# A change to a kernel

A Trainium2 kernel in raw Bass. Each change is traced through the code before it is run; then its result is given, and at the end why.

## The inputs

From the reference program:

~~~python
D_MODEL = 1024
BATCH = 1
SEQ = 512
DEPTH = 1
D_MIX = D_MODEL
HEAD_DIM = 64
ATTN_WIDTH = D_MIX // 2
CONV_WIDTH = D_MIX - ATTN_WIDTH
N_HEADS = ATTN_WIDTH // HEAD_DIM
N_KV_HEADS = 2
GQA_GROUP = N_HEADS // N_KV_HEADS
KV_WIDTH = N_KV_HEADS * HEAD_DIM
N_CONV_GROUPS = CONV_WIDTH // HEAD_DIM
WINDOW = 128
CONV_K = 3
IN_WIDTH = ATTN_WIDTH + 2 * KV_WIDTH + 3 * CONV_WIDTH
N_KEYS = 128
N_EXPERTS = N_KEYS * N_KEYS
PEER_HEADS = 8
PEER_TOPK = 16
D_KEY = 256
D_HALF = D_KEY // 2
PEER_CHUNK = 128
EPS = 1e-6
NEG = -1e30
DEPTH_2 = 2
N_MIXERS = 2
MLA_HEADS = 8
MLA_Q_LORA = 256
MLA_KV_LORA = 256
MLA_NOPE = 128
MLA_ROPE = 64
MLA_V = 128
ROPE_THETA = 10000.0
Q_BLOCK = 128
HGRN_HEADS = 8
HGRN_DK = D_MODEL // HGRN_HEADS
HGRN_DV = D_MODEL // HGRN_HEADS
HGRN_CHUNK = 64
D_FF = ((8 * D_MODEL // 3 + 255) // 256) * 256
D_PLE = 256
LN_EPS = 1e-5
RMS_EPS = 1e-6
DEEPNORM_ALPHA = (2 * DEPTH_2) ** 0.25
DEEPNORM_BETA = (8 * DEPTH_2) ** -0.25
_drawn_inputs = setup_inputs
def setup_inputs(seed=0):
    out = dict(first_inputs(seed))
    for name, value in second_inputs(seed + 1).items():
        if name != "x":
            out[name + "_2"] = value
    return out
def setup_inputs(seed=0):
    import zlib
    import numpy as np
    out = dict(_drawn_inputs(seed))
    spreads = {}
    factors = {'norm1_g': 3.454,
     'b_in': 3.007,
     'attn_sinks': 8.0,
     'attn_out_g': 5.021,
     'conv_out_g': 5.349,
     'b_out': 4.044,
     'norm2_g': 4.016,
     'final_g': 3.237,
     'mla_q_norm_2': 8.0,
     'mla_kv_norm_2': 8.0,
     'hgrn_lb_logits_2': 8.0,
     'hgrn_out_norm_2': 5.839}
    for name, (base, spread) in spreads.items():
        noise = np.random.default_rng([zlib.crc32(name.encode()), seed]).standard_normal(out[name].shape)
        drawn = base * np.exp(spread * noise) if base else spread * noise
        out[name] = __import__('jax').numpy.asarray(drawn.astype(out[name].dtype))
    for name, factor in factors.items():
        out[name] = (out[name] * factor).astype(out[name].dtype)
    return out
~~~

## The kernel

This version passes the check below. Parts that the changes do not touch are left out, as marked.

~~~python
import numpy as np
import concourse.bass as bass
from concourse import mybir
from contextlib import ExitStack
F32 = mybir.dt.float32
F32R = mybir.dt.float32r
U32 = mybir.dt.uint32
I32 = mybir.dt.int32
ALU = mybir.AluOpType
ACT = mybir.ActivationFunctionType
AX = mybir.AxisListType.X
PLANES = 74
# ... lines 13 to 15 left out
KC = D // P
TB = T // P
RING = 4
# ... lines 19 to 35 left out
PARTS = [("w_in", 18), ("w_v", 1), ("w_out", 8), ("w_query", 16), ("keys", 2), ("up", NKEY), ("down", NKEY)]
PARTS += [("dqkv", 6), ("uq", 4), ("uv", 2), ("uk", 2), ("w_o", 8)]
for _i in range(2):
    if _i:
        PARTS += [("hgrn_in", 16), ("hgrn_v", 8), ("hgrn_gate", 8), ("hgrn_o", 8)]
    PARTS += [(f"ffn_in{_i}", 2 * FF), (f"ffn_down{_i}", 24), (f"ple_proj{_i}", 2), (f"ple_gate{_i}", 8)]
FIRST = {}
# ... lines 43 to 46 left out
PRODUCTS = [("w_in", 19), ("w_out", 8), ("w_query", 16), ("keys", 16), ("up", NKEY)]
PRODUCTS += [("dqkv", 6), ("uq", 16), ("uv", 8), ("uk", 8), ("w_o", 8), ("ffn_in0", 2 * FF), ("ffn_down0", 8),
             ("ple_proj0", 8), ("ple_gate0", 8), ("hgrn_in", 32), ("hgrn_o", 8), ("ffn_in1", 2 * FF),
             ("ffn_down1", 8), ("ple_proj1", 8), ("ple_gate1", 8)]
PROD = {}
_p = 0
for _name, _n in PRODUCTS:
    PROD[_name] = _p
# ... lines 55 to 58 left out
EASED = {}
for _name, _at in (("uv", 0), ("hgrn_in", 16)):
    for _q in range(2):
        EASED[PROD[_name] + _at + 8 + _q] = 2 + PROD[_name] + _at + (PROD[_name] + _at + _q) % 2 + 1
# ... lines 63 to 68 left out
SPLITS = [("norm1", 8), ("mix", 8), ("norm2", 8), ("x_mla", 8), ("cq", 2), ("ckv", 2), ("o_mla", 8), ("mix0", 8),
          ("ff0", FF), ("p0", 2), ("ffn0", 8), ("x_hgrn", 8), ("o_hgrn", 8), ("mix1", 8), ("ff1", FF), ("p1", 2),
# ... lines 71 to 76 left out
PARTS_AT = dict(mixed=(32, 36), norm1=(0, 8), mix=(0, 8), norm2=(0, 8), x_mla=(0, 8),
                cq=(32, 36), ckv=(34, 38),
                o_mla=(24, 32), mix0=(0, 8), ff0=(22, 44), ffn0=(22, 30), p0=(16, 18), x_hgrn=(0, 8),
# ... lines 80 to 93 left out
def build(nc, stream, ada_w, x_in, params, positions, ple_in, out, gate_map, gelu_map):
    with ExitStack() as ctx:
# ... lines 96 to 139 left out
        tiles_started = sem("tiles_started")
        product_ready = sem("product_ready")
# ... lines 142 to 190 left out
        sums_ready = sem("sums_ready")
# ... lines 192 to 199 left out
        cum_ready = sem("cum_ready")
        decay_in = sem("decay_in")
        decay_ready = sem("decay_ready")
        khat_ready = sem("khat_ready")
        kt_ready = sem("kt_ready")
        kt_taken = sem("kt_taken")
        gap_ready = sem("gap_ready")
        gap_exp = sem("gap_exp")
        level_ready = sem("level_ready")
        pair_ready = sem("pair_ready")
        masked_ready = sem("masked_ready")
        intra_ready = sem("intra_ready")
        intra_taken = sem("intra_taken")
        inter_ready = sem("inter_ready")
        delta_ready = sem("delta_ready")
        inter_added = sem("inter_added")
        state_ready = sem("state_ready")
        gated_ready = sem("gated_ready")
        stored = sem("stored")
        block = ctx.enter_context(nc.Block())
        def col(name, j=0, n=1):
            return par[:, COL[name] + j:COL[name] + j + n]
        def plane(i):
            return A[:, i, :]
        class Steps:
            def __init__(self, eng, s):
                self.eng, self.sem, self.n = eng, s, 0
            def do(self, ins):
                ins.then_inc(self.sem, 1)
                self.n += 1
                return self.n
            def wait(self, n=None):
                self.eng.wait_ge(self.sem, self.n if n is None else n)
        SHIFT1, SCALE1, GATE1, SHIFT2, SCALE2, GATE2 = range(0, 48, 8)
        def ada_col(part, j=0, n=1):
            return ada[:, part + j:part + j + n]
        ADA_FIRST, ADA_RING, ADA_ROWS = 24, 0, (56, 58)
        ADA_BANKS = ((7, 1), (6, 5))
        def ada_group(g):
            first = ADA_FIRST + 8 * g if g < 4 else ADA_RING + 8 * ((g - 4) % 3)
            view = A[:, first:first + 8, :].rearrange("p (k a) t -> p k (a t)", a=2)
            return (view, ada_loaded[g], 16) if g < 4 else (view, ada_loaded[(g - 4) % 3], 32 + 16 * ((g - 4) // 3))
        def ada_row(part):
            return A[0:1, ADA_ROWS[part % 2]:ADA_ROWS[part % 2] + 2, :]
        GS1, LB, OMLB = 0, 8, 16
        TMPH = 16
        PQ, PKD, PB_, PCG, PU, PV = 24, 28, 30, 34, 38, 42
        ATT, Z, MIX, VT = 43, 47, 52, 68
        PROBS, PT = (60, 62), (64, 66)
        zv = A[:, Z:Z + 5, :].rearrange("p a t -> p (a t)")[:, 0:4 * (T + 2)].rearrange("p (c t) -> p c t", c=4)
        STAGE = 16
        SCORES = 48
        GELU = 72
        UR, GR = 16, 24
        gate_ring = A[:, GR:GR + 8, :].rearrange("p (h x) t -> p h (x t)", h=2)\
            .rearrange("p h (b n) -> p h b n", b=TB)
        accf = A[:, 64:72, :].rearrange("p a t -> p (a t)")
        staging = A[:, STAGE:STAGE + 32, :].rearrange("p a t -> p (a t)").rearrange("p (i t) -> p i t", i=NKEY)
        turned = accf[:, 2048:2048 + 4 * P].rearrange("p (a t) -> p a t", a=4)
        hot2, hot1 = (hots[:, a, :].rearrange("p (s i) -> p s i", s=4) for a in range(2))
        routed = accf[:, 1664:2048].rearrange("p (a t) -> p a t", a=3)
        DOWN, COS, SIN, ANG, POS, CQN, CKN, QN, QR, QS, KN, VM, OM = 16, 64, 65, 66, 71, 27, 29, 40, 48, 52, 56, 0, 8
        MPROBS, MPT = (64, 66), (68, 70)
        TMPO, CENTER, SG, UU, TMPD, TMPG, TMPP, PRAW = 40, 56, 16, 18, 0, 40, 48, 66
        HQ, HLF, HK, HV, HGT, HG, HKH, HKT, HO, HM, HE, HMASK = 16, 24, 32, 40, 48, 56, 64, 8, 64, 72, 0, 4
        STATES = [A[:, first:first + 2, :].rearrange("p a t -> p (a t)").rearrange("p (h e) -> p h e", h=HEADS)
                  for first in (6, 4)]
        def hi(name, j):
            return parts[name][0][:, j, :]
        def lo(name, j):
            return parts[name][1][:, j, :]
        NORM = {}
        NORM.update(norm1=(68, 72), heads=(68, 16), norm2=(68, 72), final=(68, 72),
                    cq=(68, 72), ckv=(68, 73), mix0=(68, 72), ffn0=(68, 72), hgrn=(0, 16), mix1=(68, 72),
                    ffn1=(68, 72))
        AFTER = {"mix0": "mla", "ffn0": "ffn0", "mix1": "hgrn", "ffn1": "ffn1"}
        eps_col = {1e-6: eps[:, 0:1], 1e-5: eps[:, 1:2]}
        def sm(unit, c, n=1):
            return small[:, 64 + 16 * (unit % 2) + c:64 + 16 * (unit % 2) + c + n]
        LN = {"mix0": 0, "ffn0": 1, "mix1": 2, "ffn1": 3}
# ... lines 280 to 285 stand in the diff
        @block.tensor
        def _(pe):
            mm = nc.tensor.matmul
            def tile_in(tile, i=0):
                pe.wait_ge(split_ready, i + tile + 1)
                return whi[tile % SPLIT], wlo[tile % SPLIT]
            def three(out_, left, right, start, stop):
                (lh, ll), (rh, rl) = left, right
                first = mm(out_, lh, rh, start=start, stop=False)
                mm(out_, lh, rl, start=False, stop=False)
                return first, mm(out_, ll, rh, start=False, stop=stop)
            def by_token(tiles, operand, kb, p0):
                pe.wait_ge(bank_free, 2 + p0)
                for k in range(kb):
                    wh, wl = tile_in(FIRST[tiles] + k)
                    pe.wait_ge(lo_ready, SPL[operand] + k + 1)
                    for j in range(2 * TB):
                        r, f = slice(j // 2 * P, j // 2 * P + P), slice(j % 2 * 4, j % 2 * 4 + 4)
                        right = tuple(x[:, f, :].rearrange("p b n -> p (b n)") for x in (wh, wl))
                        begun, last = three(ps[:, j, :], (hi(operand, k)[:, r], lo(operand, k)[:, r]), right, k == 0,
                                            k == kb - 1)
                        if j == 0:
                            begun.then_inc(tiles_started, 1)
                        if k == kb - 1:
                            last.then_inc(product_ready, 1)
            def linear(name, operand, kb=8, tiles=None, first=0, count=None, mean_of=None,
                       fill=lambda: None):
                t0 = FIRST[tiles or name]
                p0 = p_first = PROD[name] + first
                pad = 8 * -(-kb // 8) if kb > 8 else kb
                n = dict(PRODUCTS)[name] if count is None else count
                body = max(SPLIT, 2 * pad // 8)
                per = body * 8 // pad
                def some(t0, p0, i, np_, eased={}):
                    for q in range(np_):
                        p = p0 + q
                        pe.wait_ge(bank_free, i * per + eased.get(p, p + 1))
                        for b in range(kb):
                            s, w = divmod(q * pad + b, 8)
                            if w == 0:
                                tile_in(t0 + s, i * body)
                            wh, wl = (x[(t0 + s) % SPLIT][:, w, :] for x in (whi, wlo))
                            if p == p_first:
# ... lines 329 to 335 stand in the diff
                if mean_of:
                    def mean(j, i=0):
                        pe.wait_ge(residual_ready, i * per + RES[mean_of] + j + 1)
                        x = X[:, bass.ds(i * per + j, 1), :].rearrange("p a t -> p (a t)") if j < 0 else X[:, j, :]
                        return mm(ps[:, 4, :], ones[:], x, start=j == 0, stop=j == KC - 1)
                    some(t0, p0, 0, per)
                    some(t0 + body, p0 + per, 0, per)
                    mean(0)
                    mean(1)
                    with pe.Fori(2, loops) as i:
                        some(t0, p0, i, per)
                        mean(-2, i)
                        mean(-1, i)
                    fill()
# ... lines 350 to 363 stand in the diff
                if g >= 2:
                    pe.wait_ge(root_ready, g - 1)
                for j in range(k):
                    c = NSQ[name] + j
                    pe.wait_ge(sq_ready, c + 1)
                    out_, left = ps[:, 2 + g % 2, :], ones[:]
                    if name in PACKED:
                        out_, left = ps[0:32, 2 + g % 2, :], PACKED[name][:, 28 - 4 * j:60 - 4 * j]
                    mm(out_, left, plane(NORM[name][0] + c % 4), start=j == 0, stop=j == k - 1).then_inc(sq_used, 1)
            def spread(name):
                pe.wait_ge(rstd_ready, NUMBER[name] + 1)
                for j in range(SUMMED[name]):
                    if j >= 2:
                        pe.wait_ge(scaled_ready, SCALED[name] + j - 1)
                    left = spread_halves[:, j, :]
                    if name == "hgrn":
                        left = ident[0:32, 4 * j:4 * j + 1].broadcast_to([32, P])
                    mm(ps[:, 4 + j % 2, :], left, A[0:32, NORM[name][1], :], start=True, stop=True)\
                        .then_inc(spread_ready, 1)
            def ada_sum(g):
                part = g // 2
                tiles, loaded, value = ada_group(g)
                pe.wait_ge(loaded, value)
                for k in range(4):
                    c = 4 * (g % 2) + k
                    for a, bank in enumerate(ADA_BANKS[part == 1]):
                        last = mm(ps[0:1, bank, :], cs[:, c:c + 1], tiles[:, k, a * T:(a + 1) * T], start=c == 0,
                                  stop=c == KC - 1)
                    if k == 3:
                        last.then_inc(ada_used, 1)
            def ada_columns(part):
                pe.wait_ge(row_ready, part + 1)
                if part:
                    pe.wait_ge(ada_ready, part)
                row = ada_row(part).rearrange("p a t -> p (a t)")
                for j in range(8):
                    last = mm(ps[:, 0, part * 8 + j:part * 8 + j + 1], row[:, j * P:(j + 1) * P], ones[0:1, 0:1],
                              start=True, stop=True)
                last.then_inc(ada_sums, 1)
            pe.sem_inc(onehot_free, 4)
            pe.wait_ge(ones_ready, 1)
            pe.wait_ge(silu_ready, 1)
            for g in range(4):
                ada_sum(g)
                if g == 1:
                    sums("norm1")
            ada_columns(0)
            ada_columns(1)
            pe.wait_ge(ada_ready, 2)
            linear("w_in", "norm1", count=18)
            linear("w_in", "norm1", tiles="w_v", first=18, count=1)
            pe.wait_ge(consts_ready, 1)
            def win_scores(u):
                n, kv = divmod(u, 2)
                if u:
                    pe.wait_ge(exp_ready, u)
                lo = P if n == 0 else 0
                for g in range(4):
                    h = kv * 4 + WIN_ORDER[g]
                    r = slice(64 * (h % 2), 64 * (h % 2) + 64)
                    last = mm(ps[:, 2 + g // 2, (g % 2) * 256 + lo:(g % 2) * 256 + 256],
                              A[r, PQ + h // 2, n * P:(n + 1) * P], A[r, PKD + kv, (n - 1) * P + lo:(n + 1) * P],
                              start=True, stop=True)
                last.then_inc(scores_ready, 1)
            pe.wait_ge(bank_free, 2 + PROD["w_in"] + 6)
            win_scores(0)
            for u in range(UNITS):
                n, kv = divmod(u, 2)
                if u + 1 < UNITS:
                    win_scores(u + 1)
                if u == 0:
                    pe.wait_ge(bank_free, 2 + PROD["w_in"] + 19)
                    for tb in range(TB):
                        r = slice(tb * P, (tb + 1) * P)
                        last = nc.tensor.transpose(ps[:, 6, r], A[:, VT, r], ident[:])
                    last.then_inc(v_turned, 1)
                elif u % 2 == 0:
                    ada_columns(u // 2 + 1)
                ada_sum(4 + u)
                pe.wait_ge(probs_ready, u + 1)
                kbs = [1] if n == 0 else [0, 1]
                pv = A[:, PROBS[u % 2]:PROBS[u % 2] + 2, :].rearrange("p a (h k) -> p (a h) k", h=2)
                if u:
                    pe.wait_ge(pt_taken, u)
                for g in range(4):
                    for kb in kbs:
                        i = g * 2 + kb
                        last = nc.tensor.transpose(ps[:, 4 + i // 4, (i % 4) * P:(i % 4) * P + P],
                                                   pv[:, g, kb * P:(kb + 1) * P], ident[:])
                last.then_inc(pt_ready, 1)
                pe.wait_ge(pt_taken, u + 1)
                if u:
                    pe.wait_ge(o_taken, u)
                else:
                    pe.wait_ge(v_taken, 1)
                ptv = A[:, PT[u % 2]:PT[u % 2] + 2, :].rearrange("p a (h k) -> p (a h) k", h=4)
                for g in range(4):
                    h = WIN_ORDER[g]
                    for kb in kbs:
                        t0 = (n - 1 + kb) * P
                        last = mm(ps[64 * (h % 2):64 * (h % 2) + 64, 6, (h // 2) * P:(h // 2) * P + P],
                                  A[:, PV, t0 + kv * 64:t0 + kv * 64 + 64], ptv[:, g * 2 + kb, :],
                                  start=kb == kbs[0], stop=kb == 1)
                last.then_inc(o_ready, 1)
            ada_columns(5)
            sums("heads")
# ... lines 470 to 475 stand in the diff
                tile_in(FIRST["keys"] + t)
                raw = ring[(FIRST["keys"] + t) % RING]
                for tb in range(TB):
                    for f in range(2):
                        p = PROD["keys"] + t * 8 + tb * 2 + f
                        pe.wait_ge(bank_free, p + 1)
                        if t == 0 and tb == 0:
                            pe.wait_ge(bank_free, 2 + PROD["w_query"] + 16)
                        for j in range(4):
                            hh = t * 8 + f * 4 + j
                            q = A[:, STAGE + hh, tb * P:(tb + 1) * P]
                            last = mm(ps[:, p % 2, j * P:(j + 1) * P], q, raw[:, f * 4 + j, :], start=True, stop=True)
                            if tb == 0 and f == 0 and j == 0:
                                last.then_inc(tiles_started, 1)
                        last.then_inc(product_ready, 1)
            ps_gates = ps[:, 6:8, :].rearrange("p b (t i) -> p b t i", t=4)
            def up_step(t, i, s, k):
                p = PROD["up"] + t + s
                if k == 0:
                    tile_in(FIRST["up"] + t + s, i * 2)
                    pe.wait_ge(bank_free, i * 2 + p + 1)
                wh, wl = (x[(FIRST["up"] + t + s) % SPLIT][:, k, :] for x in (whi, wlo))
                begun, last = three(ps[:, p % 2, :], (wh, wl), (hi("norm2", k), lo("norm2", k)), k == 0, k == KC - 1)
                if k == 0:
                    begun.then_inc(tiles_started, 1)
                if k == KC - 1:
                    last.then_inc(product_ready, 1)
            def expert_up(first, n):
                def pair(i):
                    for s in range(2):
                        for k in range(KC):
                            up_step(first, i, s, k)
                if n == 2:
                    pair(0)
                else:
                    with pe.Fori(0, n // 2) as i:
                        pair(i)
            done = 0
            for tb in range(TB):
                expert_up(done, EARLY[tb])
                done += EARLY[tb]
                pe.wait_ge(route_ready, tb + 1)
                for a in range(3):
                    last = nc.tensor.transpose(ps[:, 2, a * P:(a + 1) * P], routed[:, a, :], ident[:])
                last.then_inc(route_turned, 1)
                expert_up(done, TURNING)
                done += TURNING
                toks = P // AMONG[tb]
                with pe.Fori(0, AMONG[tb] // 2) as i:
                    for s in range(2):
                        for k in range(KC):
                            up_step(done, i, s, k)
                            for m in range(toks // KC):
                                at = s * toks + k * toks // KC + m
                                tok = tb * P + at
                                pe.wait_ge(onehot_ready, i * (2 * toks) + tok + 1)
                                if at % 4 == 0:
                                    pe.wait_ge(gate_bank_free, i * (toks // 2) + tok // 4 + 1)
                                out_ = ps_gates[:, at // 4 % 2, at % 4, :]
                                mm(out_, hot2[:, at % 4, :], hot1[:, at % 4, :], start=True, stop=True)\
                                    .then_inc(onehot_free, 1)
                done += AMONG[tb]
            expert_up(done, NKEY - done)
            pe.wait_ge(bank_free, 2 + PROD["up"] + NKEY)
            pe.wait_ge(gate_bank_free, 2 + P)
            pe.wait_ge(route_taken, TB)
            def expert_down(n0, i=0):
                for s in range(4):
                    n = n0 + s
                    t = FIRST["down"] + n
                    wh, wl = tile_in(t, i * 4)
                    pe.wait_ge(mixed_lo, i * 4 + n + 1)
                    for d in range(8):
                        begun, last = three(ps[:, d, :], (wh[:, d, :], wl[:, d, :]), (hi("mixed", s), lo("mixed", s)),
                                            n == 0, n == NKEY - 1)
                        if d == 0:
                            begun.then_inc(tiles_started, 1)
                        if n == NKEY - 1:
                            last.then_inc(sums_ready, 1)
            expert_down(0)
            with pe.Fori(0, NKEY // 4 - 2) as i:
# ... lines 557 to 562 stand in the diff
            sums("ckv")
            linear("uq", "cq", kb=2)
            by_token("uv", "ckv", 2, PROD["uv"])
            linear("uk", "ckv", kb=2)
            pe.wait_ge(bank_free, 2 + PROD["uk"] + 8)
            def mla_scores(m):
                n, pair = divmod(m, 4)
                pe.wait_ge(exp_ready, UNITS + m)
                for g in range(2):
                    h = 2 * pair + g
                    out_ = ps[:, 2 + g, 0:(n + 1) * P]
                    mm(out_, A[:, QN + h, n * P:(n + 1) * P], A[:, KN + h, 0:(n + 1) * P], start=True, stop=False)
                    r = slice(64 * g, 64 * g + 64)
                    last = mm(out_, A[r, QR + pair, n * P:(n + 1) * P], A[r, DOWN + 4, 0:(n + 1) * P], start=False,
                              stop=True)
                last.then_inc(scores_ready, 1)
            pe.wait_ge(rope_ready, 2)
            mla_scores(0)
            for m in range(16):
                n, pair = divmod(m, 4)
                if m + 1 < 16:
                    mla_scores(m + 1)
                pe.wait_ge(probs_ready, UNITS + m + 1)
                pe.wait_ge(pt_taken, UNITS + m)
                pv = A[:, MPROBS[m % 2]:MPROBS[m % 2] + 2, :]
                for g in range(2):
                    for kb in range(n + 1):
                        last = nc.tensor.transpose(ps[:, 4 + g, kb * P:(kb + 1) * P], pv[:, g, kb * P:(kb + 1) * P],
                                                   ident[:])
                last.then_inc(pt_ready, 1)
                pe.wait_ge(pt_taken, UNITS + m + 1)
                pe.wait_ge(o_taken, UNITS + m)
                for g in range(2):
                    for kb in range(n + 1):
                        last = mm(ps[:, 6, g * P:(g + 1) * P], A[:, VM + 2 * pair + g, kb * P:(kb + 1) * P],
# ... lines 598 to 603 stand in the diff
                    p, t = PROD[f"ple_proj{i}"] + q, FIRST[f"ple_proj{i}"] + q // 4
                    if q % 4 == 0:
                        tile_in(t)
                    pe.wait_ge(bank_free, p + 1)
                    for b in range(2):
                        wh, wl = (x[t % SPLIT][:, q % 4 * 2 + b, :] for x in (whi, wlo))
                        if q == 0:
                            pe.wait_ge(lo_ready, SPL[f"p{i}"] + b + 1)
                        begun, last = three(ps[:, p % 2, :], (wh, wl), (hi(f"p{i}", b), lo(f"p{i}", b)), b == 0, b == 1)
                        if q % 4 == 0 and b == 0:
                            begun.then_inc(tiles_started, 1)
                    last.then_inc(product_ready, 1)
            def ffn_and_ple(i):
                linear(f"ffn_in{i}", f"mix{i}")
                linear(f"ffn_down{i}", f"ff{i}", kb=FF, mean_of=f"ffn{i}", fill=lambda: ple_products(i, 0, 1))
# ... lines 619 to 624 stand in the diff
            by_token("hgrn_v", "x_hgrn", KC, PROD["hgrn_in"] + 16)
            linear("hgrn_in", "x_hgrn", tiles="hgrn_gate", first=24, count=8)
            for h in range(HEADS):
                pe.wait_ge(khat_ready, h + 1)
                if h >= 2:
                    pe.wait_ge(kt_taken, h - 1)
                for tb in range(TB):
                    last = nc.tensor.transpose(ps[:, 2 + h % 2, tb * P:(tb + 1) * P], A[:, HKH + h, tb * P:(tb + 1) * P],
                                               ident[:])
                last.then_inc(kt_ready, 1)
            def pairs(u):
                h, lv = divmod(u, LEVELS + 1)
                if lv < LEVELS:
                    pe.wait_ge(level_ready, h * LEVELS + lv + 1)
                    k_ap = q_ap = plane(HM + (h * LEVELS + lv) % 2)
                else:
                    k_ap, q_ap = plane(HK + h), plane(HQ + h)
                if u >= 2:
                    pe.wait_ge(masked_ready, u - 1)
                for tb in range(TB):
                    r = slice(tb * P, (tb + 1) * P)
                    last = mm(ps[:, 6 + u % 2, r], k_ap[:, r], q_ap[:, r], start=True, stop=True)
                last.then_inc(pair_ready, 1)
            n_units = HEADS * (LEVELS + 1)
            pe.wait_ge(kt_taken, HEADS)
            pairs(0)
            for u in range(n_units):
                h, lv = divmod(u, LEVELS + 1)
                if u + 1 < n_units:
                    pairs(u + 1)
                pe.wait_ge(masked_ready, u + 1)
                if lv == 0 and h >= 2:
                    pe.wait_ge(intra_taken, h - 1)
                for tb in range(TB):
                    r = slice(tb * P, (tb + 1) * P)
                    last = mm(ps[:, 4 + h % 2, r], A[:, HV + h, r], A[:, HMASK + u % 2, r], start=lv == 0 and tb == 0,
                              stop=lv == LEVELS, skip_group_check=True)
                last.then_inc(intra_ready, 1)
            def chunk_delta(c):
                if c >= 2:
                    pe.wait_ge(state_ready, HEADS * (c - 1))
                r = slice(64 * (c % 2), 64 * (c % 2) + 64)
                w = slice((c // 2) * P, (c // 2) * P + P)
                for h in range(HEADS):
                    last = mm(ps[:, 2 + 2 * (c % 2) + h // 4, (h % 4) * P:(h % 4) * P + P], A[r, HKT + h, w],
                              A[r, HV + h, w], start=True, stop=True)
                last.then_inc(delta_ready, 1)
            pe.wait_ge(intra_taken, HEADS)
            chunk_delta(0)
            chunk_delta(1)
            for c in range(1, NCH):
                if c >= 3:
                    pe.wait_ge(inter_added, c - 2)
                pe.wait_ge(state_ready, HEADS * c)
                for h in range(HEADS):
                    last = mm(ps[:, 6 + c % 2, h * CH:(h + 1) * CH], STATES[(c - 1) % 2][:, h, :],
                              A[:, HLF + h, c * CH:(c + 1) * CH], start=True, stop=True)
                last.then_inc(inter_ready, 1)
                if c + 1 < NCH - 1:
                    chunk_delta(c + 1)
# ... lines 685 to 690 stand in the diff
        def _(act):
            fn = nc.scalar.activation
            def take(name, j, out_, func=ACT.Copy, **kw):
                p = PROD[name] + j
                act.wait_ge(product_ready, p + 1)
                fn(out_, ps[:, p % 2, :], func, **kw).then_inc(bank_free, 1)
            def norm(name, src, ready, width, eps):
                k = SUMMED[name]
                g = NUMBER[name]
                fn(early_root[:, g:g + 1], ones[:, 0:1], ACT.Sqrt)
                for j in range(k):
                    c = NSQ[name] + j
                    if c >= 4:
                        act.wait_ge(sq_used, c - 3)
                    ready(j)
                    fn(plane(NORM[name][0] + c % 4), src(j), ACT.Square).then_inc(sq_ready, 1)
                rows = 32 if name in PACKED else P
                act.wait_ge(sq_used, NSQ[name] + k)
                fn(A[0:rows, NORM[name][1], :], ps[0:rows, 2 + g % 2, :], ACT.Sqrt, scale=1.0 / width,
                   bias=eps_col[eps][0:rows]).then_inc(root_ready, 1)
            def high(name, src, ready, func=ACT.Copy, **kw):
                for j in range(dict(SPLITS)[name]):
                    ready(j)
                    fn(hi(name, j), src(j), func, **{k: x(j) for k, x in kw.items()}).then_inc(hi_ready, 1)
            def row_out(part):
                act.wait_ge(ada_used, 2 * part + 2)
                row = ada_row(part)
                for a, bank in enumerate(ADA_BANKS[part == 1]):
                    last = fn(row[:, a, :], ps[0:1, bank, :], ACT.Copy)
                last.then_inc(row_ready, 1)
            act.sem_inc(bank_free, 2)
            act.sem_inc(gate_bank_free, 2)
            act.wait_ge(params_loaded, 16)
            fn(cs[:], col("c", 0, 8), ACT.Silu).then_inc(silu_ready, 1)
            act.wait_ge(lb_in, 1)
            fn(small[:, 40:56], small[:, 40:56], ACT.Exp).then_inc(lb_exp, 1)
            act.wait_ge(ones_ready, 1)
            act.wait_ge(x_loaded, 16)
            norm("norm1", lambda j: X[:, j, :], lambda j: None, D, 1e-6)
            row_out(0)
            row_out(1)
            act.wait_ge(ada_ready, 2)
            high("norm1", lambda j: plane(TMPH + j), lambda j: act.wait_ge(scaled_ready, SCALED["norm1"] + j + 1),
                 ACT.Identity, bias=lambda j: ada_col(SHIFT1, j))
            for j in range(18):
                take("w_in", j, plane(PQ + j), ACT.Identity, bias=col("b_in", j))
            take("w_in", 18, plane(VT), ACT.Identity, bias=col("b_v"))
            def attention(base, n_units, exps, turned_out, o_out, extra=lambda u: None, first=lambda: None):
                for u in range(n_units):
                    if u == 0:
                        exps(0)
                        first()
                    b = base + u
                    act.wait_ge(pt_ready, b + 1)
                    if b - base >= 2:
                        act.wait_ge(o_ready, b - 1)
                    turned_out(u)
                    if u + 1 < n_units:
                        exps(u + 1)
                    extra(u)
                    act.wait_ge(o_ready, b + 1)
                    o_out(u)
            def win_exps(u):
                n, kv = divmod(u, 2)
                lo = P if n == 0 else 0
                act.wait_ge(shift_ready, u + 1)
                if u >= 2:
                    act.wait_ge(pt_ready, u - 1)
                pv = A[:, PROBS[u % 2]:PROBS[u % 2] + 2, :].rearrange("p a (h k) -> p (a h) k", h=2)
                fn(sm(u, 8, 4), sm(u, 4, 4), ACT.Exp).then_inc(sink_ready, 1)
                for g in range(4):
                    last = fn(pv[:, g, lo:2 * P], ps[:, 2 + g // 2, (g % 2) * 256 + lo:(g % 2) * 256 + 256], ACT.Exp,
                              bias=sm(u, g), accum_out=sm(u, 12 + g))
                last.then_inc(exp_ready, 1)
            def win_turned(u):
                kbs = [1] if u < 2 else [0, 1]
                src = ps[:, 4:6, :].rearrange("p b (h k) -> p (b h) k", h=4)
                dst = A[:, PT[u % 2]:PT[u % 2] + 2, :].rearrange("p a (h k) -> p (a h) k", h=4)
                if u < 2:
                    src = src.rearrange("p (g k) t -> p g k t", k=2)[:, :, 1, :]
# ... lines 771 to 786 left out
            for j in range(KC):
                take("w_out", j, plane(PQ + j), ACT.Identity, bias=col("b_out", j))
            norm("norm2", lambda j: X[:, j, :], lambda j: act.wait_ge(residual_ready, RES["w_out"] + j + 1), D, 1e-6)
# ... lines 790 to 792 left out
            for j in range(16):
                take("w_query", j, plane(STAGE + j))
# ... lines 795 to 798 left out
            def gelu_one(n0, s, i=0, waits=True):
                n, p = n0 + s, PROD["up"] + n0 + s
                if waits:
                    act.wait_ge(gelu_stored[s], i * 16 + 16 * (n // 2))
                act.wait_ge(product_ready, i * 2 + p + 1)
# ... lines 804 to 818 left out
            for tb in range(TB):
# ... lines 820 to 830 left out
                if tb == 0:
                    act.wait_ge(bank_free, 2 + PROD["keys"] + 16)
# ... lines 833 to 838 left out
                with act.Fori(0, AMONG[tb] // 2) as i:
# ... lines 840 to 855 left out
            def high_mixed(n, i=0, load=True):
                act.wait_ge(mixed_ready, i * 8 + n + 1)
                if n >= 4:
                    act.wait_ge(tiles_started, i * 8 + FIRST["down"] + n - 2)
# ... lines 860 to 890 left out
            with act.Fori(0, NKEY // 8 - 2) as i:
# ... lines 892 to 897 left out
            for j in range(6):
                take("dqkv", j, plane(DOWN + j))
            norm("cq", lambda j: plane(DOWN + j), lambda j: act.wait_ge(bank_free, 2 + PROD["dqkv"] + j + 1), 256, 1e-6)
            norm("ckv", lambda j: plane(DOWN + 2 + j), lambda j: act.wait_ge(bank_free, 2 + PROD["dqkv"] + 2 + j + 1), 256,
# ... lines 902 to 906 left out
            def take_values(name, at, first):
                for j in range(2 * TB):
                    act.wait_ge(product_ready, PROD[name] + at + j + 1)
# ... lines 910 to 933 left out
            for j in range(KC):
                take("w_o", j, plane(TMPO + j))
# ... lines 936 to 947 left out
            def ffn_and_ple(f):
# ... lines 949 to 951 left out
                with act.Fori(0, FF // 2) as i:
                    for j in range(2):
                        p = PROD[f"ffn_in{f}"] + 2 * j
                        act.wait_ge(product_ready, i * 4 + p + 1)
                        fn(plane(SG + j), ps[:, p % 2, :], ACT.Silu).then_inc(bank_free, 1)
                        act.wait_ge(product_ready, i * 4 + p + 2)
# ... lines 958 to 964 left out
                def take_ple(j0, j1):
                    for j in range(j0, j1):
                        take(f"ple_proj{f}", j, plane(TMPP + j))
# ... lines 968 to 976 left out
            for j in range(8):
                p = PROD["hgrn_in"] + 8 + j
                act.wait_ge(product_ready, p + 1)
# ... lines 980 to 1009 left out
            for j in range(KC):
                take("hgrn_o", j, plane(TMPO + j))
            ffn_and_ple(1)
        @block.vector
        def _(dve):
            v = nc.vector
            own = Steps(dve, dve_step)
            def taken(name, j):
                dve.wait_ge(bank_free, 2 + PROD[name] + j + 1)
# ... lines 1019 to 1050 left out
            dve.sem_inc(ones_ready, 1)
            dve.wait_ge(params_loaded, 16)
            lb0, lb1 = col("lb", 0, 8), col("lb", 8, 8)
            t0, t1, t2 = small[:, 32:40], small[:, 40:48], small[:, 48:56]
            own.do(v.tensor_tensor(t0, lb0, lb1, ALU.max))
            own.wait()
            own.do(v.tensor_tensor(t1, lb0, t0, ALU.subtract))
            v.tensor_tensor(t2, lb1, t0, ALU.subtract).then_inc(lb_in, 1)
            own.wait()
            dve.wait_ge(lb_exp, 1)
            own.do(v.tensor_tensor(t0, t1, t2, ALU.add))
            own.wait()
            own.do(v.reciprocal(t0, t0))
            own.wait()
            own.do(v.tensor_tensor(t1, t1, t0, ALU.mult))
            own.do(v.tensor_tensor(t2, t2, t0, ALU.mult))
# ... lines 1067 to 1151 left out
            for j in range(KC):
                taken("w_out", j)
# ... lines 1154 to 1157 left out
            dve.wait_ge(residual_ready, RES["w_out"] + KC)
# ... lines 1159 to 1311 left out
            with dve.Fori(0, NKEY // 8 - 1) as i:
# ... lines 1313 to 1319 left out
            for j in range(KC):
                dve.wait_ge(sums_ready, j + 1)
# ... lines 1322 to 1345 left out
            taken("dqkv", 5)
# ... lines 1347 to 1391 left out
            def ffn_and_ple(f):
                layer_norm(f"mix{f}", "ln_mix_g", "ln_mix_b")
                ff_hi, ff_lo = parts[f"ff{f}"]
                with dve.Fori(0, FF // 2) as i:
                    for j in range(2):
                        dve.wait_ge(bank_free, i * 4 + 2 + PROD[f"ffn_in{f}"] + 2 * j + 2)
# ... lines 1398 to 1414 left out
            residual("w_o", TMPO)
# ... lines 1416 to 1494 left out
            residual("hgrn_o", TMPO)
            ffn_and_ple(1)
        @block.gpsimd
        def _(pool):
# ... lines 1499 to 1533 left out
            pool.sem_inc(consts_ready, 1)
            def split(slot, n, i=0):
                raw, h, rest = ring[slot], whi[slot % SPLIT], wlo[slot % SPLIT]
                pool.wait_ge(weights_loaded[slot], i * 16 + 16 * (n // RING + 1))
                if n >= SPLIT:
                    pool.wait_ge(tiles_started, i * RING + n - SPLIT + 2)
                pool.sem_inc(split_begun, 1)
# ... lines 1541 to 1543 left out
            def split_tiles(n0, n1):
                loops = (n1 - n0) // RING
                with pool.Fori(0, loops) as i:
                    for n in range(n0, n0 + RING):
                        split(n % RING, n, i)
                for n in range(n0 + loops * RING, n1):
# ... lines 1550 to 1552 left out
            split_tiles(RING, FIRST["hgrn_o"])
# ... lines 1554 to 1566 left out
            split_tiles(FIRST["hgrn_o"], NTILES)
        @block.sync
        def _(sp):
# ... lines 1570 to 1583 left out
            def refills(n0, n1):
                loops = (n1 - n0) // RING
                with sp.Fori(0, loops) as i:
                    for n in range(n0, n0 + RING):
                        refill(n, i)
                for n in range(n0 + loops * RING, n1):
                    refill(n)
            refills(RING, FIRST["w_out"] + RING)
            sp.wait_ge(product_ready, PROD["w_in"] + 19)
# ... lines 1593 to 1596 left out
            refills(FIRST["w_out"] + RING, FIRST["keys"] + RING)
            for t in range(2):
                sp.wait_ge(product_ready, PROD["keys"] + 8 * (t + 1))
# ... lines 1600 to 1616 left out
def kernel(**inputs):
# ... lines 1618 to 1625 left out
    parts["w_out"] = by_output(a["w_out"])
    parts["w_query"] = by_output(a["w_query"])
# ... lines 1628 to 1634 left out
    parts["dqkv"] = by_output(w[:, np.r_[0:576, 512:576, turn, turn]])
# ... lines 1636 to 1641 left out
    parts["w_o"] = by_output(a["mla_w_o_2"][0])
    for i in range(2):
# ... lines 1644 to 1647 left out
        parts[f"ple_proj{i}"] = by_output(a["ple_w_proj_2"][i])
# ... lines 1649 to 1652 left out
    parts["hgrn_o"] = by_output(a["hgrn_w_o_2"][0])
# ... lines 1654 to 1684 left out
~~~

## The check

Each version is built for the chip and then run in the instruction-level simulator with its race detector on. The run must end, and the outputs must be finite and agree with the reference within bounds. A version can fail by a data race, a semaphore race, a deadlock, NaN or inf, wrong values, a read of memory that it has not written, or a refusal by the build. The simulator fills memory that was never written with NaN and refuses most reads of bytes that still belong to an earlier tile. The race detector takes semaphore waits and drains, with what follows from them, as order. Queue order serves between TensorE's matmuls and transposes, except in the row-tile case below; on another engine it does not order a compute instruction's write after an earlier compute instruction's read, whatever the distance. It also counts as data races, when nothing orders them, two engines on one PSUM bank and 32-partition quadrant, reads included; two matmuls from different row tiles of one tiling mode into one bank and quadrant; and two Pool instructions in which different Q7 cores both read or both write the same 16 partitions, the cores being counted from each operand's start partition. A wait on an engine's compute instruction covers its earlier compute instructions. Most reads of SBUF or PSUM bytes last written under another tensor's name are refused, padding included.

## Change 1, to the kernel above

~~~diff
--- before.py
+++ after.py
@@ -280,6 +280,7 @@
         spread_halves = A[0:32, PQ:PQ + 2, :].rearrange("p a (j m) -> p (a j) m", m=P)
         SCALED = NSQ
         PACKED = {"heads": pick_halves, "hgrn": pick_plane}
+        RELEASED = ("w_query", "dqkv", "ffn_in0", "ple_gate0", "ffn_in1", "ple_gate1")
         RES = {"w_out": 0, "peer": 8, "mla": 16, "ffn0": 24, "ple0": 32, "hgrn": 40, "ffn1": 48, "ple1": 56}
         WIN_ORDER = (0, 2, 1, 3)
         UNITS = 8
@@ -329,7 +330,7 @@
                                 pe.wait_ge(lo_ready, SPL[operand] + b + 1)
                             begun, last = three(ps[:, p % 2, :], (wh, wl), (hi(operand, b), lo(operand, b)), b == 0,
                                                 b == kb - 1)
-                            if w == 0:
+                            if w == 0 and (name not in RELEASED or p != p_first):
                                 begun.then_inc(tiles_started, 1)
                         last.then_inc(product_ready, 1)
                 loops = n // per
@@ -350,14 +351,18 @@
                     mean(KC - 2)
                     mean(KC - 1).then_inc(mean_ready, 1)
                 elif loops > 1:
-                    if p0 in EASED:
+                    peel = p0 in EASED or name in RELEASED
+                    if peel:
                         some(t0, p0, 0, per, EASED)
-                    with pe.Fori(int(p0 in EASED), loops) as i:
+                    with pe.Fori(int(peel), loops) as i:
                         some(t0, p0, i, per)
                     if n > loops * per:
                         some(t0 + loops * body, p0 + loops * per, 0, n - loops * per)
                 else:
                     some(t0, p0, 0, n, EASED)
+            def release(last):
+                pe.wait_ge(product_ready, last)
+                pe.sem_inc(tiles_started, 1)
             def sums(name):
                 k = SUMMED[name]
                 g = NUMBER[name]
@@ -470,6 +475,7 @@
             spread("heads")
             pe.wait_ge(ada_ready, 6)
             linear("w_out", "mix")
+            release(PROD["w_out"] + 8)
             sums("norm2")
             linear("w_query", "norm2")
             for t in range(2):
@@ -557,6 +563,8 @@
                 expert_down(4, i)
             expert_down(NKEY - 4)
             pe.wait_ge(residual_ready, RES["peer"] + 4)
+            pe.wait_ge(sums_ready, KC)
+            pe.sem_inc(tiles_started, 1)
             sums("final")
             linear("dqkv", "x_mla")
             sums("cq")
@@ -598,6 +606,7 @@
                                   A[:, MPT[m % 2] + g, kb * P:(kb + 1) * P], start=kb == 0, stop=kb == n)
                 last.then_inc(o_ready, 1)
             linear("w_o", "o_mla", mean_of="mla")
+            release(PROD["w_o"] + 8)
             sums("mix0")
             def ple_products(i, q0, q1):
                 for q in range(q0, q1):
@@ -619,6 +628,7 @@
                 ple_products(i, 1, 2)
                 sums(f"ffn{i}")
                 ple_products(i, 2, 8)
+                release(PROD[f"ple_proj{i}"] + 8)
                 linear(f"ple_gate{i}", f"ffn{i}")
             ffn_and_ple(0)
             linear("hgrn_in", "x_hgrn", count=16)
@@ -685,6 +695,7 @@
             sums("hgrn")
             spread("hgrn")
             linear("hgrn_o", "o_hgrn", mean_of="hgrn")
+            release(PROD["hgrn_o"] + 8)
             sums("mix1")
             ffn_and_ple(1)
         @block.scalar
~~~

### Trace

1. The hunks, in order.
 - Hunk 1 adds the Python tuple `RELEASED` with six product names. It touches no memory.
 - Hunk 2 puts a condition on the `tiles_started` increment in `some`: none when `name` is in `RELEASED` and `p == p_first`.
 - Hunk 3 peels the first trip of the loop for names in `RELEASED`, starts `Fori` at 1 for them, and defines `release(last)`, a wait on `product_ready` and then `sem_inc(tiles_started, 1)`.
 - Hunk 4 calls `release` after `w_out`, before `w_query`.
 - Hunk 5 waits for `sums_ready >= KC` and increments `tiles_started` before `dqkv`.
 - Hunk 6 calls `release` after `w_o`, before `ffn_in0`.
 - Hunk 7 calls it in `ffn_and_ple`, before `ple_gate{i}`.
 - Hunk 8 calls it after `hgrn_o`, before `ffn_in1`.
 No tile, bank, operand or shape changes. The semaphore concerned is `tiles_started`.

2. What `tiles_started` guards. Pool's `split` has `pool.wait_ge(tiles_started, i * RING + n - SPLIT + 2)` before it refills `whi[slot % SPLIT]` and `wlo[slot % SPLIT]`. For tile n it asks for n - SPLIT + 2 increments. With one per tile, that is the start of tile n - SPLIT + 1, by which tile n - SPLIT, the old holder of the slot, is finished. PE in turn has `pe.wait_ge(split_ready, i + tile + 1)` before it uses tile n. Pool and PE therefore form a ring, and a count that falls behind for good stops both.

3. Does an early increment through `release` let Pool overwrite a tile still in use? `release(PROD["w_out"] + 8)` waits for the last `w_out` product, whose increment sits on its last matmul. The Trainium skill states in its TensorE page that matmuls complete in program order, and an increment attached to the matmul fires on completion. The last `w_out` tile is therefore read out before the increment. This closes. The increment is a sequencer instruction, but the wait in front of it makes it honest. The same holds for `w_o`, `ple_proj{i}` and `hgrn_o`, each of which has eight products by `PRODUCTS`.

4. Hunk 5: does `pe.wait_ge(sums_ready, KC)` have enough increments? `expert_down(NKEY - 4)` reaches `n == NKEY - 1` and gives `last.then_inc(sums_ready, 1)` for d in 0..7, which is eight increments. KC = D // P with D_MODEL 1024 is 8. The last of the `down` matmuls is then complete. This closes.

5. Balance outside the loop. Each name in `RELEASED` has exactly one added increment in front: `w_query`, `dqkv`, `ffn_in0`, `ple_gate0`, `ffn_in1` and `ple_gate1`. The loss should then be exactly one increment for each product. In the peeled trip, for kb = 8, pad is 8, so `divmod(q * pad + b, 8)` gives s = q and w = b. There is one `w == 0` per product, and for q = 0 the increment is dropped once. The peeled trip balances its `release`.

6. Is the increment dropped again in the loop? The loop reads `with pe.Fori(int(peel), loops) as i: some(t0, p0, i, per)`. Inside, `p = p0 + q` is a Python number, with the same `p0` as in the peeled call; the trip enters only through `i`, as in `pe.wait_ge(bank_free, i * per + ...)`. `p_first` is set once by `p0 = p_first = PROD[name] + first`. The body of `Fori` is traced with q = 0 giving p == p_first. The condition `name not in RELEASED or p != p_first` is then false for q = 0 of the traced body, whatever `i` is at run time. Every trip i >= 1 loses the increment of its first tile, and `release` paid for one trip only.

7. Is `Fori` really traced once? `bass.ds(i * per + j, 1)` in `mean` picks a plane by the loop value and tests `j < 0` in Python, and `mean(-2, i)` supplies negative j for that purpose. The waits add `i * per` to Python constants. Code written so needs a run-time `i` and a body emitted once. Even if it were emitted per trip, `p` would not contain `i`, so the increment would still be missing.

8. Numbers for `w_query`. Taking tiles numbered in the order of `PARTS`, w_in has 18, w_v 1 and w_out 8, so `w_query` holds tiles 27 to 42. Before `release` the count is 27, after it 28. SPLIT is on a line left out; `ring[slot]` goes with `whi[slot % SPLIT]` for slot = n % RING with RING 4, and PE uses tile % SPLIT, so SPLIT divides 4.
 - SPLIT 2: body 2, per 2, loops 8. Peeled trip: tile 27 adds nothing, tile 28 makes 29. Trip i = 1: tile 29 adds nothing, so the count stays 29. Pool needs 30 - 2 + 2 = 30 for tile 30. Only tile 30 itself would give the thirtieth, and PE waits for `split_ready >= 31`.
 - SPLIT 4: body 4, per 4, loops 4. Peeled: 31 after tile 30. Trip 1: tile 31 adds nothing, tiles 32 to 34 make 34. Trip 2: tile 35 adds nothing, tiles 36 to 38 make 37. Trip 3: tile 39 adds nothing. Pool needs 40 - 4 + 2 = 38 for tile 40, the count is 37, and the next increment belongs to tile 40.
 - SPLIT 1: per is max(1, 2) = 2. Trip 1's first tile 29 adds nothing on 29, and tile 30 needs 31. This stops as well.

9. Can another increment make up the shortfall? The printed increments of `tiles_started` all sit on PE: those in `by_token`, `some`, the `keys` loop, `up_step`, `expert_down`, `ple_products` and the new ones. All later ones stand behind the blocked `tile_in` in PE's stream. Pool cannot go past tile 30 (or 40), since its splits are in order. No printed line breaks the cycle.

10. Does something fail earlier? Up to `w_query`, `linear("w_in", ...)` and `linear("w_out", ...)` are not in `RELEASED` and keep their increments, and `int(peel)` equals the old `int(p0 in EASED)` for them. The extra `release` increment is ordered by the wait on `product_ready` after the earlier PE increments and before the later matmuls, so the semaphore's increments are in one order. The peeled trip repeats `lo_ready` waits that already pass. No race precedes the stop.

11. The remaining places have the same fault: `ffn_in0` and `ffn_in1` loop over 2 * FF tiles, and `ple_gate` loops whenever per is below 8. They are never reached.

12. Forecast: the release idea itself holds, but the comparison with `p_first` holds in every trip of the emitted loop. `tiles_started` falls short during `w_query`, Pool waits for a count that only the blocked PE could give, and PE waits for Pool's split. This is certain on every schedule and is met first, as a hang.

Verdict before the run: it deadlocks (chance of passing: 3 in 100).

### Result

The version deadlocked.

~~~text
DeadlockException: Deadlock detected!
simulate(): machine quiescent with 64 timeline(s) still parked — deadlock:
  core 0 I-13172: parked on SemWait { wait: SyncWait { sync_type: semaphore, id: 112, ant_name: Some("tiles_started"), wait_mode: sem_ge_reg, wait_value: None, wait_reg: Some("Pool_tmp_13166") }, receive_overhead_ns: 8 }
  core 0 I-13731: parked on SemWait { wait: SyncWait { sync_type: semaphore, id: 107, ant_name: Some("split_ready"), wait_mode: sem_ge_reg, wait_value: None, wait_reg: Some("SP_tmp_13486") }, receive_overhead_ns: 0 }
  core 0 I-6833: parked on SemWait { wait: SyncWait { sync_type: semaphore, id: 113, ant_name: Some("product_ready"), wait_mode: sem_ge_imm, wait_value: Some(31), wait_reg: None }, receive_overhead_ns: 8 }
[cut]
~~~

## Why change 1 failed

Another version passed the same check. Against the failing version:

~~~diff
--- before.py
+++ after.py
@@ -317,7 +317,7 @@
                 n = dict(PRODUCTS)[name] if count is None else count
                 body = max(SPLIT, 2 * pad // 8)
                 per = body * 8 // pad
-                def some(t0, p0, i, np_, eased={}):
+                def some(t0, p0, i, np_, eased={}, released=False):
                     for q in range(np_):
                         p = p0 + q
                         pe.wait_ge(bank_free, i * per + eased.get(p, p + 1))
@@ -330,7 +330,7 @@
                                 pe.wait_ge(lo_ready, SPL[operand] + b + 1)
                             begun, last = three(ps[:, p % 2, :], (wh, wl), (hi(operand, b), lo(operand, b)), b == 0,
                                                 b == kb - 1)
-                            if w == 0 and (name not in RELEASED or p != p_first):
+                            if w == 0 and not (q == 0 and released):
                                 begun.then_inc(tiles_started, 1)
                         last.then_inc(product_ready, 1)
                 loops = n // per
@@ -353,7 +353,7 @@
                 elif loops > 1:
                     peel = p0 in EASED or name in RELEASED
                     if peel:
-                        some(t0, p0, 0, per, EASED)
+                        some(t0, p0, 0, per, EASED, name in RELEASED)
                     with pe.Fori(int(peel), loops) as i:
                         some(t0, p0, i, per)
                     if n > loops * per:
~~~

The rule comes from the code. Pool's `split` waits for `n - SPLIT + 2` increments of `tiles_started` before tile n, and PE waits for `split_ready` before it uses tile n. Each tile therefore owes one increment.

`release(PROD["w_out"] + 8)` prepays one, to replace that of the first `w_query` tile. The condition `name not in RELEASED or p != p_first` should drop that one only. But `with pe.Fori(int(peel), loops) as i: some(t0, p0, i, per)` passes the same Python `p0`, so p equals `p_first` at q = 0 in every loop trip, and each trip loses an increment.

Tiles 0 to 26 and the release give 28. Tile 27 adds none, tile 28 makes 29, tile 29 adds none. With SPLIT 2, tile 30 needs 30. Pool parks on `tiles_started`. The parked wait for `product_ready` at 31 fits this: it is likely ScalarE's `take("w_query", 3)`, since PROD["w_query"] is 27. PE's own wait is not among the printed lines.

The repair makes the drop depend on `released`, which only the peeled call passes. Loop trips count again, so it is a cure. A chip would hang too, by the code's semaphore arithmetic (not run).

The trace in hindsight. The forecast was right. Step 6 decided it: `p` carries no `i`. Step 8's SPLIT 2 branch gives a stop at tile 30. It had to branch because SPLIT's value is on a left-out line; the parked wait at 31 fits 2, while its SPLIT 4 branch would stop at tile 40.

Three side remarks are false. Step 8, "Trip 1's first tile 29 adds nothing on 29, and tile 30 needs 31": under SPLIT 1 tile n needs n + 1 increments, which needs its own start, so tile 30 would not be reached. Step 11, "`ple_gate` loops whenever per is below 8": `8 // per` exceeds 1 only for per up to 4. Step 10, "The peeled trip repeats `lo_ready` waits that already pass", has it the wrong way round: the peeled trip makes those waits first, and the loop trips repeat them. Step 11 also omits `dqkv`, whose six products have the same loop fault with SPLIT 2. The passing version has none of these shortfalls.

To carry over. When a first loop trip is peeled to skip a semaphore increment, check that the test for the skip tells the peeled call from the loop body: a Python index that leaves out the run-time loop value is the same in every trip.
